# A change to a kernel

A Trainium2 kernel in Tile. Each change is traced through the code before it is run; then its result is given, and at the end why.

## The inputs

From the reference program:

~~~python
D_MODEL = 1024
BATCH = 1
SEQ = 256
DEPTH = 2
F32 = jnp.float32
MEM_LEN = 256
HEAD_DIM = 64
BLOCK = 128
SWA_HEADS = 8
SWA_KV_HEADS = 2
WINDOW = 128
S5_WIDTH = 512
S5_GROUP = 16
S5_GROUPS = S5_WIDTH // S5_GROUP
S5_STATE = 64
CONV_WIDTH = 512
CONV_K = 31
DIFF_HEADS = 4
DIFF_V_DIM = 2 * HEAD_DIM
CROSS_HEADS = 4
CROSS_HEAD_DIM = 128
CROSS_WIDTH = CROSS_HEADS * CROSS_HEAD_DIM
FFN_DIM = 2816
N_BRANCHES = 4
A_Q = SWA_HEADS * HEAD_DIM
A_KV = SWA_KV_HEADS * HEAD_DIM
D_QK = DIFF_HEADS * 2 * HEAD_DIM
D_V = DIFF_HEADS * DIFF_V_DIM
CONV_IN = 2 * CONV_WIDTH
GATE_COLS = N_BRANCHES * D_MODEL
MIX_IN = A_Q + 2 * A_KV + 2 * D_QK + D_V + S5_WIDTH + CONV_IN + GATE_COLS
MIX_SPLITS = (A_Q, A_Q + A_KV, A_Q + 2 * A_KV, A_Q + 2 * A_KV + D_QK, A_Q + 2 * A_KV + 2 * D_QK, A_Q + 2 * A_KV + 2 * D_QK + D_V, A_Q + 2 * A_KV + 2 * D_QK + D_V + S5_WIDTH, A_Q + 2 * A_KV + 2 * D_QK + D_V + S5_WIDTH + CONV_IN)
DEEPNORM_ALPHA = (2.0 * DEPTH) ** 0.25
~~~

The reference program's inputs, by name, type and shape:

~~~text
x: float32 [1, 256, 1024]
mem: float32 [1, 256, 1024]
ffn1_w_in: float32 [2, 1024, 5632]
ffn1_w_out: float32 [2, 2816, 1024]
ffn1_ln_g: float32 [2, 1024]
ffn1_ln_b: float32 [2, 1024]
mix_w_in: float32 [2, 1024, 7936]
swa_sinks: float32 [2, 8]
swa_proj: float32 [2, 512, 1024]
s5_a_re: float32 [2, 32, 64]
s5_a_im: float32 [2, 32, 64]
s5_log_step: float32 [2, 32]
s5_b_re: float32 [2, 32, 64, 16]
s5_b_im: float32 [2, 32, 64, 16]
s5_c_re: float32 [2, 32, 16, 64]
s5_c_im: float32 [2, 32, 16, 64]
s5_d: float32 [2, 512]
s5_glu_w: float32 [2, 512, 512]
s5_glu_b: float32 [2, 512]
s5_proj: float32 [2, 512, 1024]
conv_w: float32 [2, 31, 512]
conv_b: float32 [2, 512]
conv_ln_g: float32 [2, 512]
conv_ln_b: float32 [2, 512]
conv_proj: float32 [2, 512, 1024]
diff_lq1: float32 [2, 64]
diff_lk1: float32 [2, 64]
diff_lq2: float32 [2, 64]
diff_lk2: float32 [2, 64]
diff_norm_g: float32 [2, 128]
diff_proj: float32 [2, 512, 1024]
mix_w_out: float32 [2, 1024, 1024]
mix_ln_g: float32 [2, 1024]
mix_ln_b: float32 [2, 1024]
mem_ln_g: float32 [1024]
mem_ln_b: float32 [1024]
cross_wq: float32 [2, 1024, 512]
cross_wkv: float32 [2, 1024, 1024]
cross_wo: float32 [2, 512, 1024]
cross_ln_g: float32 [2, 1024]
cross_ln_b: float32 [2, 1024]
ffn2_w_in: float32 [2, 1024, 5632]
ffn2_w_out: float32 [2, 2816, 1024]
ffn2_ln_g: float32 [2, 1024]
ffn2_ln_b: float32 [2, 1024]
~~~

## The kernel

This version passes the check below. Parts that the changes do not touch are left out, as marked.

~~~python
import math
from contextlib import ExitStack
import concourse.bass as bass
import concourse.tile as tile
from concourse import mybir
from concourse._compat import with_exitstack
F32 = mybir.dt.float32
F32R = mybir.dt.float32r
I32 = mybir.dt.int32
BF16 = mybir.dt.bfloat16
AF = mybir.ActivationFunctionType
ALU = mybir.AluOpType
AX = mybir.AxisListType
P = 128
D = 1024
SEQ = 256
DEPTH = 2
FFN = 2816
ALPHA = (2.0 * DEPTH) ** 0.25
EPS = 1e-5
NEG = -1e30
GELU_C = math.sqrt(2.0 / math.pi)
C_AQ, C_AK, C_DQ, C_DK, C_DV, C_SU, C_CU, C_GL = 0, 512, 768, 1280, 1792, 2304, 2816, 3840
NRAW = 3
CAP_FFN = 10
CAP_MIX = 6
CAP_MIX_END = 14
N4 = 35
N2 = 12
POOL_CONV = (3,)
SLIP = 0.0
FILL = 5.0
class Half:
    def __init__(self, hi, lo, n):
        self.h = hi.rearrange("p (k n) -> p k n", n=n)
        self.l = lo.rearrange("p (k n) -> p k n", n=n)
class Weights:
    def __init__(self, nc, V, S, raw_pool, new_tile, units):
        self.V, self.S = V, S
        self.nc, self.raw_pool, self.new_tile, self.units = nc, raw_pool, new_tile, units
        self.n_dma = self.n_split = self.n_taken = self.n_freed = 0
        self.raw, self.ready = {}, {}
        self.cap = CAP_FFN
        self.hold = False
    def _dma(self, parts=1):
        u = self.n_dma
        key, ap, k, n = self.units[u]
        t = self.raw_pool.tile([P, 2048], F32, tag="raw", name="raw")
# ... lines 49 to 58 left out
        self.raw[u] = t
        self.n_dma += 1
    def _split(self):
        i = self.n_split
        u, h = divmod(i, 2)
        while self.n_dma <= u:
            self._dma()
        src = self.raw[u][:, h * 1024:(h + 1) * 1024]
        hi, lo = self.new_tile(F32R), self.new_tile(F32R)
        self.S.copy(out=hi, in_=src)
        self.V.tensor_tensor(out=lo, in0=src, in1=hi.bitcast(F32), op=ALU.subtract)
        self.ready[i] = Half(hi, lo, self.units[u][3])
        self.n_split += 1
    def pump(self, n=1):
        while n > 0 and not self.hold and self.n_split < 2 * len(self.units) and self.n_split - self.n_freed < self.cap:
            self._split()
            n -= 1
        while self.n_dma < len(self.units) and 2 * (self.n_dma - NRAW + 1) <= self.n_split:
            self._dma()
    def take(self, key):
        i = self.n_taken
        if i >= self.n_split:
            self._split()
        self.pump()
        assert self.units[i // 2][0] == key, (self.units[i // 2][0], key)
        self.n_taken += 1
        return self.ready.pop(i)
    def free(self, n=1):
        self.n_freed += n
        self.pump()
class Pace:
    COST = {"pe": (0.0, 0.00042), "dve": (0.07, 0.00104), "act": (0.03, 0.00093), "pool": (0.1, 0.0022)}
    AHEAD = 6.0
    def __init__(self):
        self.t = dict.fromkeys(self.COST, 0.0)
        self.ready = {}
        self.last = 0.0
    def wrap(self, eng, name):
        return Paced(self, eng, name)
    def issue(self, name, op, out, ins):
        n = math.prod(out.shape[1:])
        if name == "pe":
            n *= 2 if op == "transpose" else 4 if ins[0].dtype == F32 else 1
        start = max(self.t[name], self.t["pe"] - self.AHEAD)
        for x in ins:
            for k in self.parts(x):
                e, t = self.ready.get(k, (name, 0.0))
                if e != "pe" or name != "pe":
                    start = max(start, t + (0.12 if e == name else 0.2))
        c0, c1 = self.COST[name]
        end = self.t[name] = start + c0 + c1 * n
        for k in self.parts(out):
            self.ready[k] = name, end
        self.last = max(self.last, end)
    def parts(self, x):
        size = 1 + sum((n - 1) * abs(st) for st, n in list(x.ap)[1:])
        o = x.offset % max(1, list(x.ap)[0][0])
        return [(x.tensor.name, i) for i in range(o // 128, (o + size - 1) // 128 + 1)]
class Paced:
    def __init__(self, pace, eng, name):
        self.pace, self.eng, self.name = pace, eng, name
    def __getattr__(self, op):
        f = getattr(self.eng, op)
        def emit(*a, **k):
            aps = [x for x in list(a) + [v for n, v in k.items() if n not in ("out", "accum_out")] if hasattr(x, "tensor")]
            out = k["out"] if "out" in k else aps.pop(0)
            if "dma" not in op:
                self.pace.issue(self.name, op, out, aps)
            return f(*a, **k)
        return emit
@with_exitstack
def hybrid_decoder_kernel(ctx: ExitStack, tc: tile.TileContext, io, dbg=None, depth=DEPTH):
    nc = tc.nc
    V, S, G, T = nc.vector, nc.scalar, nc.gpsimd, nc.tensor
    out = io["out"]
    if dbg and "_pe" in dbg:
        T = dbg["_pe"](T)
    pace = Pace()
    est = pace.t
    T, V, S, G = (pace.wrap(e, n) for e, n in ((T, "pe"), (V, "dve"), (S, "act"), (G, "pool")))
    def mark(name):
        if dbg and "_mark" in dbg:
            dbg["_mark"](name)
    const = ctx.enter_context(tc.tile_pool(name="const", bufs=1))
    raw_pool = ctx.enter_context(tc.tile_pool(name="raw", bufs=NRAW))
    p4 = ctx.enter_context(tc.tile_pool(name="p4", bufs=N4))
    p2 = ctx.enter_context(tc.tile_pool(name="p2", bufs=N2))
    small = ctx.enter_context(tc.tile_pool(name="small", bufs=24))
    psum = ctx.enter_context(tc.tile_pool(name="psum", bufs=8, space=bass.MemoryType.PSUM))
    dram = ctx.enter_context(tc.tile_pool(name="dram", bufs=1, space=bass.MemoryType.DRAM))
    ctx.enter_context(tc.manual_schedule())
    def ps():
        return psum.tile([P, 512], F32, tag="b", name="b")
    def t4(dt=F32):
        return p4.tile([P, 1024], dt, tag="s4", name="s4")
    def t2(dt=F32):
        return p2.tile([P, 512], dt, tag="s2", name="s2")
    def sm(n=16):
        return small.tile([P, 32], F32, tag="sm", name="sm")[:, 0:n]
    def dump(name, ap):
        if dbg is not None and name in dbg:
            nc.sync.dma_start(out=dbg[name], in_=ap)
    def mm3(o, lh, ll, rh, rl, start, stop, skip=False):
        T.matmul(o, lh, rh, start=start, stop=False, skip_group_check=skip)
        T.matmul(o, lh, rl, start=False, stop=False, skip_group_check=skip)
        T.matmul(o, ll, rh, start=False, stop=stop, skip_group_check=skip)
    def mm(o, lhsT, rhs, start=True, stop=True, skip=False):
        T.matmul(o, lhsT, rhs, start=start, stop=stop, skip_group_check=skip)
    def tt(eng, o, a, b, op):
        eng.tensor_tensor(out=o, in0=a, in1=b, op=op)
    def stt(o, a, s, b, op0, op1):
        V.scalar_tensor_tensor(out=o, in0=a, scalar=s, in1=b, op0=op0, op1=op1)
    def ts(eng, o, a, s1, s2, op0, op1):
        eng.tensor_scalar(out=o, in0=a, scalar1=s1, scalar2=s2, op0=op0, op1=op1)
    def w_cols(key, ap, c0):
        rows = ap.shape[0]
        return [(key, ap[r:r + 512, c0:c0 + 512].rearrange("(k p) n -> p k n", p=P), 4, 512) for r in range(0, rows, 512)]
    def w_256(key, ap, c0):
        return [(key, ap[:, c0:c0 + 256].rearrange("(k p) n -> p k n", p=P), 8, 256)]
    def w_rows(key, ap, r0):
        return [(key, ap[r0:r0 + 256, :].rearrange("(k p) n -> p k n", p=P), 2, 1024)]
    def ffn_units(w_in, w_out):
        u = w_cols("gate0", w_in, 0) + w_cols("up0", w_in, FFN)
        u += w_256("gate", w_in, 512) + w_256("up", w_in, FFN + 512)
        u += w_rows("out", w_out, 0) + w_rows("out", w_out, 256)
        for s in range(3, 11):
            u += w_256("gate", w_in, s * 256) + w_256("up", w_in, FFN + s * 256)
            if s < 9:
                u += w_rows("out", w_out, (s - 1) * 256)
        for s in range(8, 11):
            u += w_rows("out", w_out, s * 256)
        return u
    MIX_ORDER = (3, 0, "swa_proj", 1, "glu", "diff_proj", "s5_proj", 2, "conv_proj")
# ... lines 192 to 214 left out
    W = Weights(nc, V, S, raw_pool, t4, units)
# ... lines 216 to 224 left out
    ident = const.tile([P, P], F32, name="ident")
    G.iota(iota[:, 0:P], pattern=[[1, P]], base=0, channel_multiplier=-1, allow_small_or_imprecise_dtypes=True)
    G.tensor_scalar(out=ident, in0=iota[:, 0:P], scalar1=0.0, scalar2=1.0, op0=ALU.is_equal, op1=ALU.mult)
    mhalf = const.tile([P, 8], F32, name="mhalf")
    G.memset(mhalf, -0.5)
    def bcast_rows(dst, row):
        nc.sync.dma_start(out=dst, in_=row.partition_broadcast(P))
    def transpose_blocks(src, nb):
        b = ps()
        for i in range(nb):
            T.transpose(b[:, i * P:(i + 1) * P], src[:, i * P:(i + 1) * P], ident)
        return b
    def split_psum(b, hi, lo, scale=None):
        if scale is None:
            S.copy(out=hi, in_=b)
            tt(V, lo, b, hi.bitcast(F32), ALU.subtract)
        else:
            S.activation(out=hi, in_=b, func=AF.Copy if isinstance(scale, float) else AF.Identity, scale=scale)
            stt(lo, b, scale, hi.bitcast(F32), ALU.mult, ALU.subtract)
    def new_T():
        return [[t4(F32R), t4(F32R)], [t4(F32R), t4(F32R)]]
    def emit_T(xc, xT, c):
        for h in range(2):
            b = transpose_blocks(xc[:, h * 512:(h + 1) * 512], 4)
            hi, lo = (xT[s][h].rearrange("p (k t) -> p k t", t=SEQ)[:, :, c * P:(c + 1) * P] for s in range(2))
            split_psum(b.rearrange("p (k t) -> p k t", t=P), hi, lo)
    def xs(xT, s, kc, c=None):
        t = xT[s][kc // 4][:, (kc % 4) * SEQ:(kc % 4 + 1) * SEQ]
        return t if c is None else t[:, c * P:(c + 1) * P]
    def rstd(r, var, eps):
        n = r.shape[1]
        V.tensor_scalar(out=r, in0=var, scalar1=eps, scalar2=None, op0=ALU.add)
        tt(G, r, r, mhalf[:, 0:n], ALU.pow)
    class Norm:
        def __init__(self, z, g, b, eps):
            self.z, self.g, self.b, self.eps = z, g, b, eps
            self.st, self.mv, self.r = sm(12), sm(2), sm(1)
        def half(self, h, bank=None, f=None):
            s = slice(h * 512, (h + 1) * 512)
            if bank is not None:
                stt(self.z[:, s], bank, f, self.z[:, s], ALU.mult, ALU.add)
            V.bn_stats(out=self.st[:, h * 6:(h + 1) * 6], in_=self.z[:, s])
        def scale(self):
            V.bn_aggr(out=self.mv, in_=self.st)
            V.tensor_scalar(out=self.r, in0=self.mv[:, 1:2], scalar1=self.eps, scalar2=None, op0=ALU.add)
            tt(G, self.r, self.r, mhalf[:, 0:1], ALU.pow)
        def apply(self, h):
            s = slice(h * 512, (h + 1) * 512)
            stt(self.z[:, s], self.z[:, s], self.mv[:, 0:1], self.g[:, s], ALU.subtract, ALU.mult)
            stt(self.z[:, s], self.z[:, s], self.r, self.b[:, s], ALU.mult, ALU.add)
        def finish(self, pump):
            self.scale()
            if pump:
                W.pump()
            self.apply(0)
            self.apply(1)
    def block_norm(xc, g, b):
        return Norm(xc, g, b, EPS / (ALPHA * ALPHA))
    def load_ln(g_row, b_row):
        g, b = t4(), t4()
        bcast_rows(g, g_row)
        bcast_rows(b, b_row)
        return g, b
    lanes, ready = {}, {}
    gens, fill = [], []
    clock = [0]
    def lane(name, tasks):
        lanes[name] = list(tasks)
    def run_task(name, q):
        _, key, f = q.pop(0)
        pace.last = 0.0
        wait = f() or 0.0
        ready[name, key] = pace.last + 0.2 + wait
    def tick():
        clock[0] += 1
        W.pump()
        for g in list(gens):
            if next(g, None) is None:
                gens.remove(g)
        for name, q in lanes.items():
            if q and q[0][0] <= clock[0] and ready.get((name, q[0][1]), 0.0) <= est["pe"] + SLIP:
                run_task(name, q)
        while fill and est["dve"] < est["pe"] + FILL:
            fill.pop(0)()
    def ensure(name):
        q = lanes.get(name, [])
        while q:
            run_task(name, q)
    def prod_tok(keys, xT, nk, before_c1=None, done=None):
        hv = {}
        banks = [[None, None] for _ in keys]
        for c in range(2):
            for i, key in enumerate(keys):
                b = ps()
                for kc in range(nk):
                    if before_c1 and c == 0 and i == len(keys) - 1 and kc == nk - 4:
                        before_c1()
                    if c == 0 and kc % 2 == 0:
                        hv[i, kc // 2] = W.take(key)
                    w = hv[i, kc // 2]
                    if before_c1 and c == 0 and i == 0:
                        mm(b, xs(xT, 0, kc, c), w.h[:, kc % 2], kc == 0, False)
                        mm(b, xs(xT, 0, kc, c), w.l[:, kc % 2], False, False)
                        if kc == nk - 1:
                            for k in range(nk):
                                mm(b, xs(xT, 1, k, c), hv[i, k // 2].h[:, k % 2], False, k == nk - 1)
                    else:
                        mm3(b, xs(xT, 0, kc, c), xs(xT, 1, kc, c), w.h[:, kc % 2], w.l[:, kc % 2], kc == 0, kc == nk - 1)
                    if c == 1 and kc % 2 == 1:
                        W.free()
                    if kc % 4 == 3:
                        tick()
                banks[i][c] = b
                if done:
                    done(i, c, b)
        return banks
    def prod_feat(key, xT, nk, mid=None):
        banks = [ps(), ps()]
        for kh in range(nk // 2):
            if mid and kh == nk // 2 - 1:
                mid()
            w = W.take(key)
            for m in range(4):
                o = banks[m // 2][:, (m % 2) * SEQ:(m % 2 + 1) * SEQ]
                for k in range(2):
                    kc = kh * 2 + k
                    mm3(o, w.h[:, k, m * P:(m + 1) * P], w.l[:, k, m * P:(m + 1) * P], xs(xT, 0, kc), xs(xT, 1, kc), kc == 0 and m % 2 == 0, kc == nk - 1, skip=True)
            W.free()
            tick()
        return banks
    def ffn(xT, x, ln, before_c1, after_start=None, res=None, cap_end=CAP_FFN):
        gb, ub = prod_tok(("gate0", "up0"), xT, 8, before_c1)
        th = []
        for c in range(2):
            t = t2()
            S.activation(out=t, in_=gb[c], func=AF.Tanh, scale=0.5)
            stt(t, t, 1.0, gb[c], ALU.add, ALU.mult)
# ... lines 362 to 382 left out
        def step_mid(bk):
            t, hi, lo = t2(), t2(F32R), t2(F32R)
            S.activation(out=t, in_=bk[0], func=AF.Tanh, scale=0.5)
            stt(t, t, 1.0, bk[0], ALU.add, ALU.mult)
            tt(V, t, t, bk[1], ALU.mult)
            S.copy(out=hi, in_=t)
            tt(V, lo, t, hi.bitcast(F32), ALU.subtract)
            return hi.rearrange("p (f t) -> p f t", t=SEQ), lo.rearrange("p (f t) -> p f t", t=SEQ)
# ... lines 391 to 393 left out
        def out_mm(w, gT, f, c, h):
            mm3(acc[c][h], gT[0][:, f, c * P:(c + 1) * P], gT[1][:, f, c * P:(c + 1) * P],
                w.h[:, 0, h * 512:(h + 1) * 512], w.l[:, 0, h * 512:(h + 1) * 512], done[c][h] == 0, done[c][h] == n_f - 1)
            done[c][h] += 1
        def step_out(gT, nf):
            for f in range(nf):
                w = W.take("out")
                for c in range(2):
                    for h in range(2):
                        out_mm(w, gT, f, c, h)
                W.free()
                tick()
        g0 = (t4(F32R).rearrange("p (f t) -> p f t", t=SEQ), t4(F32R).rearrange("p (f t) -> p f t", t=SEQ))
        def start_T():
            for c in range(2):
                b = transpose_blocks(th[c], 4)
                split_psum(b.rearrange("p (f t) -> p f t", t=P), g0[0][:, :, c * P:(c + 1) * P], g0[1][:, :, c * P:(c + 1) * P])
# ... lines 411 to 415 left out
        for s in range(3, 11):
            pend.append(step_mid(step_in()))
            if s < 9:
                step_out(pend.pop(0), 2)
            if s == 9:
                w_ln = load_ln(*ln)
        ws = [(W.take("out"), W.take("out")) for _ in pend]
        W.cap = cap_end
        for c in range(2):
            nm = block_norm(x[c], *w_ln)
            for h in range(2):
                for i, (w2, gT) in enumerate(zip(ws, pend)):
                    if c == 1 and h == 1 and i == 2 and res is not False:
                        emit_T(x[0], res, 0)
                    for f in range(2):
                        out_mm(w2[f], gT, f, c, h)
                nm.half(h, acc[c][h], 0.25 / ALPHA)
                if c == 0 or h == 0:
                    tick()
            if c == 1:
                W.free(6)
            nm.finish(c == 1)
            if c == 0 and res is None:
                res = new_T()
        W.cap = CAP_FFN
        return x, res
    memD = [[dram.tile([P, 1024], F32, name=f"memT{s}{h}") for h in range(2)] for s in range(2)]
    def mem_norm():
        W.cap = CAP_FFN - 2
        g, b = load_ln(io["mem_ln_g"], io["mem_ln_b"])
        mem = [t4(), t4()]
        for c in range(2):
            nc.sync.dma_start(out=mem[c], in_=m_in[0, c])
        for _ in range(3):
# ... lines 450 to 468 left out
        W.cap = CAP_FFN
    memT = []
    def mem_load():
        mT = new_T()
        for s in range(2):
            for h in range(2):
                nc.sync.dma_start(out=mT[s][h].bitcast(F32), in_=memD[s][h])
        memT.append(mT)
    def cross(l, xT, x, before_c1):
        mT = memT.pop()
        W.cap = CAP_FFN
        kb = prod_feat("kv", mT, 8, before_c1)
        kT = t4()
        for m in range(2):
            S.copy(out=kT[:, m * 512:(m + 1) * 512], in_=kb[m])
        qb = prod_tok(("wq",), xT, 8)[0]
        sc = 1.0 / math.sqrt(128.0)
        e_all, qTs, sbs = [], [], []
        def q_copy(c):
            q = t2()
            if c:
                V.tensor_copy(out=q, in_=qb[c])
            else:
                S.copy(out=q, in_=qb[c])
            return q
        def q_trans(c):
            b = transpose_blocks(qs[c], 4)
            qT = t2()
            if c:
                V.tensor_copy(out=qT, in_=b)
            else:
                S.copy(out=qT, in_=b)
            qTs.append(qT)
        def scores(c):
            e = t4()
            mx, sums = sm(4), sm(4)
            sb = [ps(), ps()]
            for h in range(4):
                mm(sb[h // 2][:, (h % 2) * 256:(h % 2 + 1) * 256], qTs[c][:, h * P:(h + 1) * P], kT[:, h * 256:(h + 1) * 256])
            for i in range(2):
                V.tensor_reduce(out=mx[:, 2 * i:2 * i + 2], in_=sb[i].rearrange("p (h k) -> p h k", k=256), axis=AX.X, op=ALU.max)
# ... lines 510 to 517 left out
            tt(V, e3, e3, r.unsqueeze(2).to_broadcast([P, 4, 256]), ALU.mult)
            e_all.append(e)
        v = t4()
        hv = [W.take("kv") for _ in range(4)]
        def v_half(b, c, k0, k1):
            for kc in range(k0, k1):
                w = hv[kc // 2]
                mm3(b, xs(mT, 0, kc, c), xs(mT, 1, kc, c), w.h[:, kc % 2], w.l[:, kc % 2], kc == 0, kc == 7)
                if c == 1 and kc % 2 == 1:
                    W.free()
            tick()
        W.hold = True
        qs = [q_copy(0), q_copy(1)]
        q_trans(0)
        vb = [ps(), ps()]
        v_half(vb[0], 0, 0, 4)
        q_trans(1)
        scores(0)
        v_half(vb[0], 0, 4, 8)
        S.copy(out=v[:, 0:512], in_=vb[0])
        scores(1)
        v_half(vb[1], 1, 0, 4)
        v_half(vb[1], 1, 4, 8)
        S.copy(out=v[:, 512:1024], in_=vb[1])
        w_ln = load_ln(io["cross_ln_g"][l], io["cross_ln_b"][l])
        oT = (t4(F32R), t4(F32R))
        pTs = {}
        def trans(c):
            pT = pTs[c] = t4()
            for i in range(2):
                b = transpose_blocks(e_all[c][:, i * 512:(i + 1) * 512], 4)
                if i:
                    S.copy(out=pT[:, i * 512:(i + 1) * 512], in_=b)
                else:
                    V.tensor_copy(out=pT[:, i * 512:(i + 1) * 512], in_=b)
        def pv(c):
            pT = pTs[c]
            ob = ps()
            for h in range(4):
                for mt in range(2):
                    mm(ob[:, h * P:(h + 1) * P], v[:, mt * 512 + h * P:mt * 512 + (h + 1) * P],
                       pT[:, (2 * h + mt) * P:(2 * h + mt + 1) * P], mt == 0, mt == 1)
            o3 = [o.rearrange("p (k t) -> p k t", t=SEQ)[:, :, c * P:(c + 1) * P] for o in oT]
            split_psum(ob.rearrange("p (k t) -> p k t", t=P), o3[0], o3[1])
        ws = [[W.take("wo"), W.take("wo")], [W.take("wo"), W.take("wo")]]
        def wo(c, before_end=None):
            nm = block_norm(x[c], *w_ln)
            for h in range(2):
                bk = ps()
                for kc in range(4):
                    if before_end and h == 1 and kc == 3:
                        before_end()
                    w = ws[h][kc // 2]
                    mm3(bk, oT[0][:, kc * SEQ + c * P:kc * SEQ + (c + 1) * P], oT[1][:, kc * SEQ + c * P:kc * SEQ + (c + 1) * P],
                        w.h[:, kc % 2], w.l[:, kc % 2], kc == 0, kc == 3)
                nm.half(h, bk, 1.0 / ALPHA)
                if c == 0 or h == 0:
                    tick()
            if c == 1:
                W.free(4)
            nm.finish(c == 1)
        W.hold = False
        trans(0)
        trans(1)
        pv(0)
        pv(1)
        wo(0)
        res = new_T()
        wo(1, lambda: emit_T(x[0], res, 0))
        return x, res
    NL = DEPTH
    prm = {}
    def load_params():
        rows = t2()[:, 0:P]
        rows2 = t4()[:, 0:512]
        V.memset(rows, 0.0)
        nc.sync.dma_start(out=rows[0:32], in_=io["s5_a_re"].rearrange("l (j a) p -> (l j) (a p)", a=2))
        nc.sync.dma_start(out=rows[32:64], in_=io["s5_a_im"].rearrange("l (j a) p -> (l j) (a p)", a=2))
        nc.sync.dma_start(out=rows[64:66], in_=io["diff_norm_g"])
        ls = sm(2)
        nc.sync.dma_start(out=ls[96:128], in_=io["s5_log_step"].rearrange("l (j a) -> (l j) a", a=2))
        yield 1
        yield 1
        V.tensor_copy(out=rows[96:128].rearrange("q (a p) -> q a p", a=2), in_=ls[96:128].unsqueeze(2).to_broadcast([32, 2, 64]))
# ... lines 602 to 609 left out
        for _ in range(4):
# ... lines 611 to 613 left out
        pa = const.tile([P, P], F32, name="pa")
        V.tensor_copy(out=pa, in_=b[:, 0:P])
# ... lines 616 to 618 left out
        pc = const.tile([P, 4, 72], F32, name="pc")
        V.tensor_copy(out=pc, in_=b[:, 0:288].rearrange("p (m r) -> p m r", m=4))
        ts(V, pc[:, :, 0:62], pc[:, :, 0:62], 0.5, None, ALU.mult, ALU.bypass)
        ts(V, pc[:, :, 64:66], pc[:, :, 64:66], 0.5, None, ALU.mult, ALU.bypass)
        ph = const.tile([P, 4, 4], F32, name="ph")
        ts(V, ph, pc[:, :, 68:72], 0.5, None, ALU.mult, ALU.bypass)
        ng = const.tile([P, 2], F32, name="ng")
# ... lines 626 to 629 left out
        sink = const.tile([P, NL, 8], F32, name="sink")
# ... lines 631 to 638 left out
        V.tensor_reduce(out=sums, in_=pr.rearrange("p i l d -> p (i l) d"), axis=AX.X, op=ALU.add)
        ex = sm(4)
        S.activation(out=ex, in_=sums, func=AF.Exp)
        nlam = const.tile([P, NL], F32, name="nlam")
# ... lines 643 to 647 left out
    def make_biases():
        biasA = const.tile([P, 8, 256], BF16, name="biasA")
        biasD = const.tile([P, 4, 256], BF16, name="biasD")
# ... lines 651 to 661 left out
        mask = const.tile([P, 12], F32, name="mask")
# ... lines 663 to 665 left out
        V.tensor_scalar(out=it, in0=it, scalar1=4, scalar2=None, op0=ALU.logical_shift_right)
        V.tensor_copy(out=v, in_=it)
# ... lines 668 to 673 left out
    def s5_scalars():
# ... lines 675 to 677 left out
        keep = const.tile([P, 5, 32], F32, name="s5k")
        n_ = [0]
        def w():
            n_[0] += 1
            return work[:, n_[0] - 1]
# ... lines 683 to 746 left out
        V.reciprocal(out=den, in_=den)
# ... lines 748 to 756 left out
        pw = const.tile([P, 8, 2, 32], F32, name="pw")
        V.tensor_copy(out=pw[:, 0, 0], in_=ct)
        V.tensor_copy(out=pw[:, 0, 1], in_=st_)
# ... lines 760 to 767 left out
        m4 = const.tile([P, 32], F32, name="m4")
# ... lines 769 to 771 left out
    def cmul(o, a, b, conj, tmp, eng=None):
        e = eng or V
        m0, m1 = tmp
        tt(e, m0, a[0], b[0], ALU.mult)
        tt(e, m1, a[1], b[1], ALU.mult)
        tt(e, o[0], m0, m1, ALU.add if conj else ALU.subtract)
        tt(e, m0, a[1], b[0], ALU.mult)
        tt(e, m1, a[0], b[1], ALU.mult)
        tt(e, o[1], m0, m1, ALU.subtract if conj else ALU.add)
    s5_raw = {}
    def s5_load(l):
        bn = t2()
        bv = [bn[:, i * 256:(i + 1) * 256].rearrange("p (j c) -> p j c", j=16) for i in range(2)]
        cn = [t2(), t2()]
        for i, n in enumerate(("s5_b_re", "s5_b_im")):
            nc.sync.dma_start(out=bv[i], in_=io[n][l].rearrange("(j a) p c -> (a p) j c", a=2))
        for t, n in zip(cn, ("s5_c_re", "s5_c_im")):
            src = io[n][l].rearrange("(q g) c p -> (g c) q p", q=4)
            for a in range(2):
                nc.sync.dma_start(out=t.rearrange("p (q a s) -> p q a s", q=4, a=2)[:, :, a], in_=src)
        s5_raw[l] = bv, cn
    def s5_prepare(l, res):
# ... lines 794 to 810 left out
        B = [t4(), t4()]
# ... lines 812 to 825 left out
        E = [t4(), t4()]
# ... lines 827 to 836 left out
        for h in range(2):
            BR = [t4(), t4()]
# ... lines 839 to 850 left out
        res[l] = (E, B4, Ckv, C4v, Kt)
    uD = [dram.tile([512, SEQ], F32, name=f"u{l}") for l in range(DEPTH)]
    yD = [dram.tile([512, SEQ], F32, name=f"y{l}") for l in range(DEPTH)]
    gpad = const.tile([P, 4, SEQ + 30], F32, name="gpad")
    G.memset(gpad[:, :, 0:30], 0.0)
    def mixer(l, xT, x, before_c1, s5):
# ... lines 857 to 859 left out
        L = {}
        def s5_u():
            nc.scalar.dma_start(out=uD[l].rearrange("(q p) t -> p q t", p=P), in_=u3)
            return 4.0
        def s5_gather():
            U = L["U"] = t4()
            src = uD[l].rearrange("(j g c) (s b) -> g s c j b", g=2, c=16, s=4)
            for g in range(2):
                for s in range(4):
                    r = g * 64 + s * 16
                    nc.scalar.dma_start(out=U[r:r + 16].rearrange("p (j b) -> p j b", j=16), in_=src[g, s])
            return 7.0
        MV, Wm, MT = {}, {}, {}
        def s5_pad(h, i):
            if "E" not in L:
                for g in gens:
                    for _ in g:
                        pass
                gens.clear()
                L.update(zip(("E", "B4", "Ck", "C4", "K"), s5.pop(l)))
            bp = MV[h, i] = t4()
            bv = bp.rearrange("p (j g s c) -> p j g s c", j=8, g=2, s=4)
            for g in range(2):
                S.activation(out=bv[:, :, g], in_=L["B4"][i][:, :, 8 * h:8 * h + 8].rearrange("p s j c -> p j s c"), func=AF.Identity, scale=mask[:, 8 + g:9 + g])
        def s5_mv(h, i):
            bp, mv = MV[h, i], t4()
            for u in range(2):
                b = transpose_blocks(bp[:, u * 512:(u + 1) * 512], 4)
                S.copy(out=mv[:, u * 512:(u + 1) * 512], in_=b)
            MV[h, i] = mv
        def s5_w(h):
            hs = slice(8 * h, 8 * h + 8)
            for i in range(2):
                Wm[h, i] = t4()
            for i, g in ((i, g) for i in range(2) for g in range(2)):
                wv = Wm[h, i].rearrange("p (j g s c) -> p j g s c", j=8, g=2, s=4)
                m = mask[:, 8 + g:9 + g]
                S.activation(out=wv[:, :, g, 0:3], in_=L["Ck"][i][:, 1:4, hs].rearrange("p s j c -> p j s c"), func=AF.Identity, scale=m)
                S.activation(out=wv[:, :, g, 3], in_=L["C4"][i][:, hs], func=AF.Identity, scale=m)
        def s5_mt(h):
            MT[h] = t4()
            mv = MT[h].rearrange("p (j g c) -> p j g c", j=8, g=2)
            kv = L["K"][:, h * 512:(h + 1) * 512].rearrange("p (j c) -> p j c", j=8)
            for g in range(2):
                S.activation(out=mv[:, :, g], in_=kv, func=AF.Identity, scale=mask[:, 4 * g:4 * g + 1])
                for s in range(1, 4):
                    o = mv[:, :, g, 16 * s:64]
                    stt(o, kv[:, :, 0:64 - 16 * s], mask[:, 4 * g + s:4 * g + s + 1], o, ALU.mult, ALU.add)
        def s5_in(h):
            U = L["U"]
# ... lines 910 to 931 left out
        def s5_state(h):
# ... lines 933 to 937 left out
            X = [x_[:, hs].rearrange("p (j b) -> p j b", j=8) for x_ in L["X"]]
# ... lines 939 to 947 left out
        def s5_out(h):
            U, X = L["U"], L["X"]
            yb = ps()
            for j in range(8):
                o = yb[:, j * 64:(j + 1) * 64]
                c = slice((8 * h + j) * 64, (8 * h + j + 1) * 64)
                mm(o, MT[h][:, j * P:(j + 1) * P], U[:, c], True, False)
                mm(o, Wm[h, 0][:, j * P:(j + 1) * P], X[0][:, c], False, False)
                mm(o, Wm[h, 1][:, j * P:(j + 1) * P], X[1][:, c], False, True)
            if h == 0:
                L["Y"] = t4()
            S.copy(out=L["Y"][:, h * 512:(h + 1) * 512], in_=yb)
        def s5_scatter():
            Y = L.pop("Y")
            dst = yD[l].rearrange("(j g c) (s b) -> g s c j b", g=2, c=16, s=4)
            for g in range(2):
                for s in range(4):
                    r = g * 64 + s * 16
                    nc.scalar.dma_start(out=dst[g, s], in_=Y[r:r + 16].rearrange("p (j b) -> p j b", j=16))
            return 7.0
        def s5_y():
            yT = L["yT"] = t4()
            nc.scalar.dma_start(out=yT.rearrange("p (q t) -> p q t", q=4), in_=yD[l].rearrange("(q p) t -> p q t", p=P))
            return 6.0
# ... lines 972 to 996 left out
        W.cap = CAP_MIX
# ... lines 998 to 1025 left out
        c3 = t4().rearrange("p (m t) -> p m t", m=4)
        def conv_taps(m, k0, k1):
            for k in range(k0, k1):
                w = pc[:, m, l * 31 + k:l * 31 + k + 1]
                src = gpad[:, m, k:k + SEQ]
                if m in POOL_CONV:
                    if k == 0:
                        ts(G, c3[:, m], src, w, pc[:, m, 62 + l:63 + l], ALU.mult, ALU.add)
                    else:
                        t = t2()[:, 0:SEQ]
                        ts(G, t, src, w, 0.0, ALU.mult, ALU.add)
                        tt(G, c3[:, m], c3[:, m], t, ALU.add)
                elif k == 0:
                    ts(V, c3[:, m], src, w, pc[:, m, 62 + l:63 + l], ALU.mult, ALU.add)
                else:
                    stt(c3[:, m], src, w, c3[:, m], ALU.mult, ALU.add)
# ... lines 1042 to 1055 left out
        def conv_act():
            hT = L["hT"] = (t4(F32R), t4(F32R))
            for i in range(2):
                b = ps()
                for m in range(2):
                    for c in range(2):
                        T.transpose(b[:, m * SEQ + c * P:m * SEQ + (c + 1) * P], cn[c][:, (2 * i + m) * P:(2 * i + m + 1) * P], ident)
                t, y = t2(), t2()
                for m in range(2):
                    mm_ = 2 * i + m
# ... lines 1066 to 1068 left out
                stt(y, t, 1.0, y, ALU.add, ALU.mult)
                s = slice(i * 512, (i + 1) * 512)
                S.copy(out=hT[0][:, s], in_=y)
                tt(V, hT[1][:, s], y, hT[0][:, s].bitcast(F32), ALU.subtract)
        for k in range(31):
            for m in range(4):
                fill.append(lambda m=m, k=k: conv_taps(m, k, k + 1))
        mark("akv")
        kb = ps()
        for h in range(2):
            w = W.take("kv")
            for m in range(2):
                for k in range(4):
                    kc = 4 * h + k
                    mm3(kb[:, m * SEQ:(m + 1) * SEQ], w.h[:, k, m * P:(m + 1) * P], w.l[:, k, m * P:(m + 1) * P],
                        xs(xT, 0, kc), xs(xT, 1, kc), kc == 0 and m == 0, kc == 7, skip=True)
            W.free()
            tick()
        akv = t2()
        S.copy(out=akv, in_=kb)
        akT = akv[:, 0:SEQ]
        aqb = prod_feat("aq", xT, 8)
# ... lines 1091 to 1094 left out
        S.copy(out=av, in_=b[:, 0:SEQ].rearrange("p (c d) -> p c d", c=2))
# ... lines 1096 to 1130 left out
        def transposed(e0, e1, n):
            o0, o1 = t2(), t4()
            b = transpose_blocks(e0, n)
            S.copy(out=o0[:, 0:n * P], in_=b[:, 0:n * P])
            for i in range(n // 2):
                b = transpose_blocks(e1[:, i * 512:(i + 1) * 512], 4)
                S.copy(out=o1[:, i * 512:(i + 1) * 512], in_=b)
            return o0, o1
        biasA, biasD = prm["biasA"], prm["biasD"]
        osb, dosb = [], []
        def swa_scores(t, c):
            head = lambda r: (r // 2) * 4 + 2 * t + r % 2
            scores(("a", t), c, lambda r, c: aq3[64 * (r // 2):64 * (r // 2) + 64, 2 * t + r % 2, c * P:(c + 1) * P],
                   lambda r, s: akT[64 * (r // 2):64 * (r // 2) + 64, s], lambda r: biasA[:, head(r)])
        def swa_soft(t):
            snk = prm["sink"][:, l].rearrange("p (g u i) -> p g u i", g=2, u=2)[:, :, t]
            s4 = sm(4)
            V.tensor_copy(out=s4.rearrange("p (g i) -> p g i", g=2), in_=snk)
            att["a", t] = softmax(("a", t), s4)[0:3]
        def swa_trans(t):
            e0, e1, r = att["a", t]
            att["a", t] = (*transposed(e0, e1, 4), r)
        def halves(o):
            if not o:
                t = t4()
                o.extend([t[:, 0:512], t[:, 512:1024]])
            return o
# ... lines 1158 to 1173 left out
        def swa_end():
            aoT = L["aoT"] = (t4(F32R), t4(F32R))
            for c in range(2):
                b = transpose_blocks(osb[c], 4)
                o3 = [o.rearrange("p (k t) -> p k t", t=SEQ)[:, :, c * P:(c + 1) * P] for o in aoT]
                split_psum(b.rearrange("p (k t) -> p k t", t=P), o3[0], o3[1])
        def attention_lane(name, scores, soft, trans, pv, end):
            o = [(scores, 0, 1), (scores, 0, 0), (soft, 0), (scores, 1, 1), (scores, 1, 0), (trans, 0), (soft, 1), (pv, 0), (trans, 1), (pv, 1)]
            lane(name, [(0, ("s", t) if f is scores else t, lambda f=f, t=t, k=k: f(t, *k)) for f, t, *k in o] + [(0, 1, end)])
# ... lines 1183 to 1191 left out
        def diff_scores(t, c):
            hd = lambda r: 2 * t + r % 2
            scores(("d", t), c, lambda r, c: dq3[64 * (r // 2):64 * (r // 2) + 64, hd(r), c * P:(c + 1) * P],
                   lambda r, s: dk3[64 * (r // 2):64 * (r // 2) + 64, hd(r), s], lambda r: biasD[:, hd(r)])
# ... lines 1196 to 1208 left out
        def diff_trans(t):
            e0, e1, ra = att["d", t]
            att["d", t] = (*transposed(e0, e1, 2), ra)
# ... lines 1212 to 1232 left out
        def diff_end():
            doT = L["doT"] = (t4(F32R), t4(F32R))
            for c in range(2):
                b = transpose_blocks(dosb[c], 4)
                o3 = [o.rearrange("p (k t) -> p k t", t=SEQ)[:, :, c * P:(c + 1) * P] for o in doT]
                split_psum(b.rearrange("p (k t) -> p k t", t=P), o3[0], o3[1], scale=prm["ng"][:, l:l + 1])
        attention_lane("diff", diff_scores, diff_soft, diff_trans, diff_pv, diff_end)
        merged = []
        def gate(br):
            if br not in gates:
                gates[br] = [t4(), t4()]
            gs = gates[br]
            for h in range(1 if br == 3 else 0, 2):
                bk = prod_tok(("gl",), xT, 8)[0]
                for c in range(2):
                    S.activation(out=gs[c][:, h * 512:(h + 1) * 512], in_=bk[c], func=AF.Tanh, scale=0.5)
        def project(key, oT, br, first=False):
            gs = gates.pop(br)
            if first:
                merged.extend([t4(), t4()])
            oT2 = [[oT[0]], [oT[1]]]
            for h in range(2):
                bk = prod_tok((key,), oT2, 4)[0]
                s = slice(h * 512, (h + 1) * 512)
                for c in range(2):
                    if first:
                        stt(merged[c][:, s], gs[c][:, s], 1.0, bk[c], ALU.add, ALU.mult)
                    else:
                        stt(gs[c][:, s], gs[c][:, s], 1.0, bk[c], ALU.add, ALU.mult)
                        tt(G, merged[c][:, s], merged[c][:, s], gs[c][:, s], ALU.add)
# ... lines 1263 to 1277 left out
        for kh in range(2):
# ... lines 1279 to 1287 left out
        for i in range(2):
# ... lines 1289 to 1295 left out
            hi, lo = (o[:, s].rearrange("p (q b s) -> p q s b", q=2, s=4) for o in sT)
            S.copy(out=hi, in_=tv)
            tt(V, lo, tv, hi.bitcast(F32), ALU.subtract)
        mark("proj d")
        ensure("diff")
        dump(f"diff{l}", L["doT"][0].bitcast(F32))
        project("diff_proj", L["doT"], 3)
        dump(f"s5o{l}", sT[0].bitcast(F32))
        project("s5_proj", sT, 1)
        mark("gate c")
        while fill:
            fill.pop(0)()
        lane("conv", [(0, 0, conv_norm), (0, 0, conv_act)])
        ready["conv", 0] = max(est["dve"], est["pool"]) + 0.4
        gate(2)
        mark("proj c")
        ensure("conv")
        dump(f"conv{l}", L["hT"][0].bitcast(F32))
        w_ln = load_ln(io["mix_ln_g"][l], io["mix_ln_b"][l])
        mem_load()
        gs = gates.pop(2)
        mT = new_T()
        def merge_last(h, c, b):
            if h == 0 and c == 1:
                emit_T(merged[0], mT, 0)
            s = slice(h * 512, (h + 1) * 512)
            stt(gs[c][:, s], gs[c][:, s], 1.0, b, ALU.add, ALU.mult)
            tt(V, merged[c][:, s], merged[c][:, s], gs[c][:, s], ALU.add)
        prod_tok(("conv_proj", "conv_proj"), [[L["hT"][0]], [L["hT"][1]]], 4, None, merge_last)
        dump(f"merged{l}", merged[0])
        mark("mix out")
        W.cap = CAP_MIX_END
        hv = {}
        for c in range(2):
            nm = block_norm(x[c], *w_ln)
            for h in range(2):
                b = ps()
                for kc in range(8):
                    if c == 0 and kc % 2 == 0:
                        hv[h, kc // 2] = W.take("mix_out")
                    if c == 0 and h == 0 and kc == 4:
                        emit_T(merged[1], mT, 1)
                    if c == 1 and h == 1 and kc == 6:
                        emit_T(x[0], res, 0)
                    w = hv[h, kc // 2]
                    mm3(b, xs(mT, 0, kc, c), xs(mT, 1, kc, c), w.h[:, kc % 2], w.l[:, kc % 2], kc == 0, kc == 7)
                    if kc % 4 == 3 and not (c == 1 and h == 1):
                        tick()
                nm.half(h, b, 0.5 / ALPHA)
            if c == 1:
                W.free(8)
            nm.finish(c == 1)
            if c == 0:
                res = new_T()
        return x, res
    xT = new_T()
    emit_T(x[0], xT, 0)
    def prepare(l):
        s5_load(l)
        if l == 0:
            make_biases()
            yield from load_params()
        else:
            for _ in range(6):
                yield 1
        yield from s5_prepare(l, s5)
    s5 = {}
    for l in range(depth):
        mark(f"ffn1 {l}")
        x, nT = ffn(xT, x, (io["ffn1_ln_g"][l], io["ffn1_ln_b"][l]), lambda: emit_T(x[1], xT, 1), prepare(l))
        xT = nT
        dump(f"ffn1_{l}", x[0])
        mark(f"mixer {l}")
        x, nT = mixer(l, xT, x, lambda: emit_T(x[1], xT, 1), s5)
        xT = nT
        dump(f"mix_{l}", x[0])
        mark(f"cross {l}")
        x, nT = cross(l, xT, x, lambda: emit_T(x[1], xT, 1))
        xT = nT
        dump(f"cross_{l}", x[0])
        last = l == depth - 1
        mark(f"ffn2 {l}")
        x, nT = ffn(xT, x, (io["ffn2_ln_g"][l], io["ffn2_ln_b"][l]), lambda: emit_T(x[1], xT, 1), res=False if last else None, cap_end=CAP_FFN + 2)
        xT = nT
        dump(f"ffn2_{l}", x[0])
    o = out.rearrange("b (c p) d -> b c p d", p=P)
    for c in range(2):
        for h in range(2):
            nc.sync.dma_start(out=o[0, c, :, h * 512:(h + 1) * 512], in_=x[c][:, h * 512:(h + 1) * 512])
_INS = ['x', 'mem', 'ffn1_w_in', 'ffn1_w_out', 'ffn1_ln_g', 'ffn1_ln_b', 'mix_w_in', 'swa_sinks', 'swa_proj',
# ... lines 1386 to 1389 left out
        'cross_wq', 'cross_wkv', 'cross_wo', 'cross_ln_g', 'cross_ln_b',
        'ffn2_w_in', 'ffn2_w_out', 'ffn2_ln_g', 'ffn2_ln_b']
_OUTS = [((1, 256, 1024), 'float32')]
def kernel(**inputs):
# ... lines 1394 to 1399 left out
    arrays, io = {}, {}
    for name in _INS:
        a = _np.ascontiguousarray(inputs[name])
        arrays[f"in_{name}_dram"] = a
        io[name] = nc.dram_tensor(f"in_{name}_dram", a.shape, _mybir.dt.from_np(a.dtype), kind="ExternalInput").ap()
    io["out"] = nc.dram_tensor("out_0_dram", _OUTS[0][0], _mybir.dt.float32, kind="ExternalOutput").ap()
# ... lines 1406 to 1410 left out
~~~

## The check

Each version is built for the chip and then run in the instruction-level simulator with its race detector on. The run must end, and the outputs must be finite and agree with the reference within bounds. A version can fail by a data race, a semaphore race, a deadlock, NaN or inf, wrong values, a read of memory that it has not written, or a refusal by the build. The simulator fills memory that was never written with NaN and refuses most reads of bytes that still belong to an earlier tile. Tile gives a tile its slot at its first write; tiles of one tag take their slots in the order in which the code first writes them, while other ready work may be reordered; a deadlock over slots is found when the kernel is built.

## Change 1, to the kernel above

~~~diff
--- before.py
+++ after.py
@@ -95,7 +95,7 @@
         self.last = 0.0
     def wrap(self, eng, name):
         return Paced(self, eng, name)
-    def issue(self, name, op, out, ins):
+    def issue(self, name, op, out, ins, accum):
         n = math.prod(out.shape[1:])
         if name == "pe":
             n *= 2 if op == "transpose" else 4 if ins[0].dtype == F32 else 1
@@ -106,6 +106,8 @@
                 if e != "pe" or name != "pe":
                     start = max(start, t + (0.12 if e == name else 0.2))
         c0, c1 = self.COST[name]
+        if accum and name == "act":
+            c0 += 0.23
         end = self.t[name] = start + c0 + c1 * n
         for k in self.parts(out):
             self.ready[k] = name, end
@@ -123,7 +125,7 @@
             aps = [x for x in list(a) + [v for n, v in k.items() if n not in ("out", "accum_out")] if hasattr(x, "tensor")]
             out = k["out"] if "out" in k else aps.pop(0)
             if "dma" not in op:
-                self.pace.issue(self.name, op, out, aps)
+                self.pace.issue(self.name, op, out, aps, "accum_out" in k)
             return f(*a, **k)
         return emit
 @with_exitstack
@@ -243,8 +245,8 @@
             stt(lo, b, scale, hi.bitcast(F32), ALU.mult, ALU.subtract)
     def new_T():
         return [[t4(F32R), t4(F32R)], [t4(F32R), t4(F32R)]]
-    def emit_T(xc, xT, c):
-        for h in range(2):
+    def emit_T(xc, xT, c, halves=(0, 1)):
+        for h in halves:
             b = transpose_blocks(xc[:, h * 512:(h + 1) * 512], 4)
             hi, lo = (xT[s][h].rearrange("p (k t) -> p k t", t=SEQ)[:, :, c * P:(c + 1) * P] for s in range(2))
             split_psum(b.rearrange("p (k t) -> p k t", t=P), hi, lo)
@@ -317,8 +319,8 @@
             for i, key in enumerate(keys):
                 b = ps()
                 for kc in range(nk):
-                    if before_c1 and c == 0 and i == len(keys) - 1 and kc == nk - 4:
-                        before_c1()
+                    if before_c1 and c == 0 and i == len(keys) - 1 and kc in (nk - 5, nk - 2):
+                        before_c1((0,) if kc == nk - 5 else (1,))
                     if c == 0 and kc % 2 == 0:
                         hv[i, kc // 2] = W.take(key)
                     w = hv[i, kc // 2]
@@ -341,8 +343,8 @@
     def prod_feat(key, xT, nk, mid=None):
         banks = [ps(), ps()]
         for kh in range(nk // 2):
-            if mid and kh == nk // 2 - 1:
-                mid()
+            if mid and kh >= nk // 2 - 2:
+                mid((kh - nk // 2 + 2,))
             w = W.take(key)
             for m in range(4):
                 o = banks[m // 2][:, (m % 2) * SEQ:(m % 2 + 1) * SEQ]
@@ -425,9 +427,9 @@
             nm = block_norm(x[c], *w_ln)
             for h in range(2):
                 for i, (w2, gT) in enumerate(zip(ws, pend)):
-                    if c == 1 and h == 1 and i == 2 and res is not False:
-                        emit_T(x[0], res, 0)
                     for f in range(2):
+                        if c == 1 and h == 1 and f == 1 and i > 0 and res is not False:
+                            emit_T(x[0], res, 0, (i - 1,))
                         out_mm(w2[f], gT, f, c, h)
                 nm.half(h, acc[c][h], 0.25 / ALPHA)
                 if c == 0 or h == 0:
@@ -565,8 +567,8 @@
             for h in range(2):
                 bk = ps()
                 for kc in range(4):
-                    if before_end and h == 1 and kc == 3:
-                        before_end()
+                    if before_end and h == 1 and kc in (1, 3):
+                        before_end((kc // 2,))
                     w = ws[h][kc // 2]
                     mm3(bk, oT[0][:, kc * SEQ + c * P:kc * SEQ + (c + 1) * P], oT[1][:, kc * SEQ + c * P:kc * SEQ + (c + 1) * P],
                         w.h[:, kc % 2], w.l[:, kc % 2], kc == 0, kc == 3)
@@ -583,7 +585,7 @@
         pv(1)
         wo(0)
         res = new_T()
-        wo(1, lambda: emit_T(x[0], res, 0))
+        wo(1, lambda hs: emit_T(x[0], res, 0, hs))
         return x, res
     NL = DEPTH
     prm = {}
@@ -1333,10 +1335,10 @@
                 for kc in range(8):
                     if c == 0 and kc % 2 == 0:
                         hv[h, kc // 2] = W.take("mix_out")
-                    if c == 0 and h == 0 and kc == 4:
-                        emit_T(merged[1], mT, 1)
-                    if c == 1 and h == 1 and kc == 6:
-                        emit_T(x[0], res, 0)
+                    if c == 0 and h == 1 and kc in (2, 4):
+                        emit_T(merged[1], mT, 1, (kc // 2 - 1,))
+                    if c == 1 and h == 1 and kc in (5, 7):
+                        emit_T(x[0], res, 0, (kc // 2 - 2,))
                     w = hv[h, kc // 2]
                     mm3(b, xs(mT, 0, kc, c), xs(mT, 1, kc, c), w.h[:, kc % 2], w.l[:, kc % 2], kc == 0, kc == 7)
                     if kc % 4 == 3 and not (c == 1 and h == 1):
@@ -1362,20 +1364,20 @@
     s5 = {}
     for l in range(depth):
         mark(f"ffn1 {l}")
-        x, nT = ffn(xT, x, (io["ffn1_ln_g"][l], io["ffn1_ln_b"][l]), lambda: emit_T(x[1], xT, 1), prepare(l))
+        x, nT = ffn(xT, x, (io["ffn1_ln_g"][l], io["ffn1_ln_b"][l]), lambda hs: emit_T(x[1], xT, 1, hs), prepare(l))
         xT = nT
         dump(f"ffn1_{l}", x[0])
         mark(f"mixer {l}")
-        x, nT = mixer(l, xT, x, lambda: emit_T(x[1], xT, 1), s5)
+        x, nT = mixer(l, xT, x, lambda hs: emit_T(x[1], xT, 1, hs), s5)
         xT = nT
         dump(f"mix_{l}", x[0])
         mark(f"cross {l}")
-        x, nT = cross(l, xT, x, lambda: emit_T(x[1], xT, 1))
+        x, nT = cross(l, xT, x, lambda hs: emit_T(x[1], xT, 1, hs))
         xT = nT
         dump(f"cross_{l}", x[0])
         last = l == depth - 1
         mark(f"ffn2 {l}")
-        x, nT = ffn(xT, x, (io["ffn2_ln_g"][l], io["ffn2_ln_b"][l]), lambda: emit_T(x[1], xT, 1), res=False if last else None, cap_end=CAP_FFN + 2)
+        x, nT = ffn(xT, x, (io["ffn2_ln_g"][l], io["ffn2_ln_b"][l]), lambda hs: emit_T(x[1], xT, 1, hs), res=False if last else None, cap_end=CAP_FFN + 2)
         xT = nT
         dump(f"ffn2_{l}", x[0])
     o = out.rearrange("b (c p) d -> b c p d", p=P)
~~~

### Trace

1. The diff, in order.
   - `issue` takes `accum` and adds 0.23 to an ACT estimate. It touches only the Python estimates.
   - `emit` passes `"accum_out" in k` to it.
   - `emit_T` takes `halves`; per half it touches one `ps()` bank, and `xT[0][h]`, `xT[1][h]` (tag s4).
   - `prod_tok` calls `before_c1` at kc = nk-5 and nk-2 with one half each.
   - `prod_feat` calls `mid` at the last two kh.
   - The end of `ffn` emits one half of `x[0]` at i = 1 and i = 2, f = 1.
   - `wo` emits the halves at kc 1 and 3.
   - In mix out, `merged[1]` moves from h 0, kc 4 to h 1, kc 2 and 4. `x[0]` goes at kc 5 and 7.
   - The lambdas take `hs`.

2. Pace. `accum` is a bool and `c0` is a local float. The estimates steer `tick` and `fill`, so they may move lane work, but by themselves they write no device memory. Every `issue` caller printed is `emit`, which passes five arguments.

3. `prod_tok`, nk = 8: kc 3 gives `(0,)`, kc 6 gives `(1,)`, both at c = 0 and the last key. Matmuls there read `xs(xT, s, kc, 0)`, columns 0:128 of each 256-column chunk. The emission writes columns 128:256, first read at c = 1, after both calls. The transposes use their own bank, so the open group in `b` keeps its bits. Closed.

4. `prod_feat`, nk = 8: kh 2 gives `(0,)`, kh 3 gives `(1,)`. In `cross` its operand is `mT`, while the callback writes `xT`, first read by `prod_tok(("wq",), xT, 8)` afterwards. Both halves are there by then.

5. The end of `ffn`: `W.free(6)` against `ws` of pairs gives three entries in `pend`, so i runs 0, 1, 2. i = 1, f = 1 gives half 0; i = 2, f = 1 gives half 1. `res` is created at the end of c = 0. Both halves are written once, and `res is not False` still guards the last layer. The callback in `wo`: kc 1 gives 0, kc 3 gives 1. Every half is covered.

6. Mix out, values. `merged[1]` at h 1: kc 2 gives half 0, kc 4 gives half 1. The c = 0 matmuls read only `xs(mT, ..., 0)`, written whole by `merge_last`. The c = 1 reads come later. `x[0]`: 5//2-2 = 0, 7//2-2 = 1. The data are right if the instructions can run.

7. Does the later place for `merged[1]` fit the slots of s4? The pool has `N4 = 35`. `_split` takes two s4 tiles: `hi` written by `S.copy`, `lo` by `V.tensor_tensor`. Under `CAP_MIX = 6`, `conv_proj` frees its four halves, each with a pump, so 6 splits stand ahead, all of `mix_out`. Then `W.cap = CAP_MIX_END`, 14. Splits through c = 0:
   - h 0: take kc 0: 7; kc 2: 8; tick after kc 3: 9; take kc 4: 10; kc 6: 11; tick after kc 7: 12.
   - h 1: take kc 0: 13; kc 2: 14, the cap.

   No weight tile is released in c = 0, because each of the eight `mix_out` halves is read again at c = 1.

8. Other s4 tiles alive there: `mT` 4, the memory tiles from `mem_load` 4 (written before, read in `cross`), `w_ln` 2, and `merged[1]` 1 until its transposes are done. That is 11. The lines that allocate `x` are left out; if it is in s4, add 2.
   - Old emission point: 10 splits, 20 + 11 = 31 (33 with `x`). It fits within 35.
   - New point: 14 splits, 28 + 11 = 39 (41). It does not fit.
   - Even without `x`, 12 splits fill 24 + 11 = 35, so `hi` of split 13, at h 1 kc 0, finds no slot.

9. How did the old code get past 35 at all, since it also reaches 28 weight tiles in c = 0? After `merged[1]` was emitted, PE could go on through c = 0 h 1 and c = 1 h 0 with no further help from ACT or V. A tile's slot goes free with its last reader, not with `W.free`, so the end of c = 1 h 0 returns the 8 tiles of `hv[0, *]`. Splits 13 and 14 may wait for that. At the `x[0]` emission the total is 20 + 4 + 4 + 2 + 4 for `res` = 34, or 36 with `x` if all four `mT` tiles are counted. The latter overshoots by one.

10. Correction to that 36: at c = 1, h 1, kc 6 the first `mT` half, chunks kc 0 to 3, has had its last reader, so `mT[0][0]` and `mT[1][0]` are free and the total is 34. The old count closes either way.

11. Can the new order do the same? What could free a slot for split 13?
   - `hv[0, *]` needs c = 1, h 0, which reads `xs(mT, ., kc, 1)`.
   - Those columns are written by `split_psum` (`S.copy`, then V) in the `emit_T(merged[1], ...)` calls at h 1, kc 2 and 4.
   - Those ACT and V instructions stand after splits 13 and 14 in code, under `tc.manual_schedule()`. The Trainium skill states that the ScalarE and VectorE queues are strict FIFO, so a waiting split holds them back.
   - `merged[1]` goes free only after its transposes, written after split 14 too. PE may run them, since their bank needs no s4 slot. That gives at most 1 slot, while splits 13 and 14 need 4 beyond the 12 already there.
   - `w_ln`, `mT` and the memory tiles have later readers; `x` is held throughout.

   With that one slot and no `x`: 34 held, `hi` of 13 takes the 35th, and `lo` of 13 has none. So V waits for `hv[0, *]`, which waits on PE at c = 1, which waits on V's `lo` in `split_psum`. The cycle is closed.

12. Does a smaller start count save it? Each `W.free()` in `conv_proj` pumps one split back, and ticks top up, so 6 is kept. Even from 5, 13 splits plus 10 tiles is 36. Lines left out of `_dma` hold the load from DRAM and do not change the s4 count.

13. Weighing. The moved data and halves are right everywhere, and no race or PSUM sharing shows. The move of `merged[1]` behind splits 13 and 14 makes a slot cycle in mix out of layer 0, independent of timing. The doubt left is whether the builder may lift the emission's copies past a split that waits for a slot; explicit manual scheduling speaks against it. The forecast is a deadlock over s4 slots, found at build.

Verdict before the run: it deadlocks (chance of passing: 9 in 100).

### Result

The version deadlocked.

~~~text
DeadlockException: Deadlock detected!
Tile s4_5189 (needed by I-5191, InstTensorTensor from kernel.py::129) is waiting for a slot of tag 's4' (without tag= or offset=, a tile's tag is its name) of pool 'p4' (bufs=35); all of that tag's slots are held by s4_4978, s4_4979, s4_4988, s4_4989, s4_5026, s4_5027, s4_5030, s4_5031, s4_5032, s4_5033, s4_5038, s4_5039, s4_5040, s4_5041, s4_5079, s4_5080, s4_5089, s4_5090, s4_5118, s4_5119, s4_5128, s4_5129, s4_5140, s4_5141, s4_5150, s4_5151, s4_5162, s4_5163, s4_5166, s4_5167, s4_5178, s4_5179, s4_5188, s4_77, s4_78.
Tile raw_5192 (needed by I-5193, InstDMACopy from kernel.py::58) is waiting for a slot of tag 'raw' (without tag= or offset=, a tile's tag is its name) of pool 'raw' (bufs=3); all of that tag's slots are held by raw_5132, raw_5154, raw_5170.
If the tiles on a line above must be live at the same time, raise bufs= for their tag or give some of them another tag.
  line 1408, in kernel: with _tile.TileContext(nc) as tc:
~~~

## Trying a fix

Step 11 found this cycle. The 35 holders include `s4_77` and `s4_78`, likely `x`, so it bites one split earlier: `s4_5188` and `s4_5189` are likely `hi` and `lo` of split 12, at the tick ending h 0. The fix puts both `merged[1]` emissions ahead of that split.

~~~diff
--- before.py
+++ after.py
@@ -1336,5 +1336,5 @@
                     if c == 0 and kc % 2 == 0:
                         hv[h, kc // 2] = W.take("mix_out")
-                    if c == 0 and h == 1 and kc in (2, 4):
+                    if c == 0 and h == 0 and kc in (2, 4):
                         emit_T(merged[1], mT, 1, (kc // 2 - 1,))
                     if c == 1 and h == 1 and kc in (5, 7):
~~~

At h 0, kc 4 ten splits hold 20 tiles; `x`, `w_ln`, the memory tiles, `mT` and `merged[1]` add 13, so 33 of 35 slots are used. Splits 12 to 14 may then wait for `hv[0, *]`, since nothing behind them feeds c = 1. The `x[0]` halves peak near 34. The remaining risk is a second fault in the mixer of layer 1 or another split emission that this one hid, which seems small. Chance of passing: 90 in 100.

The patched version passed the check.

The run confirms the cure; the patched version was not run on a chip. It gives up the later place for `merged[1]`: half 0 now stands at h 0, kc 2, even before the old kc 4, but the halves stay split. The forecast's "nothing behind them feeds c = 1" is too wide: the norm of `x[0]`, transposed at h 1, stands behind them. Only c = 1, h 0 needs nothing from there. The forecast's "peak near 34" is too high: by c = 1, h 1, kc 5 the first two `mix_out` halves of h 1 have also had their last readers, so each `x[0]` emission needs at most 28 slots with `x` counted. Counting `x` in s4 rests on left-out lines.

## Why change 1 failed

A split may wait for a slot only if no instruction behind it on the same engine feeds the readers that free the slot. The rule comes from the manual schedule together with the in-order ScalarE and VectorE queues. Before the change the copies of `merged[1]` stood ahead of the first split that had to wait, so PE could finish c = 1, h 0 and release the weight tiles with no further help from those engines.

The raw tile is likely a consequence, since its buffers wait for the same stalled splits.

On a chip. The build stops while the instructions are being ordered, so no program exists and nothing reaches a chip.

The trace in hindsight. The verdict was right. Step 11 decided it: the split waits for weight tiles whose last readers need copies queued behind that split.

Steps 8 and 11 stop at the wrong split. Step 8 says "so `hi` of split 13, at h 1 kc 0, finds no slot", and step 11 says "`lo` of 13 has none". Both leave `x` out. With it held and `merged[1]` gone, 12 others plus 23 weight tiles fill 35, and the `lo` of split 12 waits, at the tick that step 7 counted. Step 13 carries splits 13 and 14 into its conclusion, but the emission's place behind split 12 was already enough.

Step 9 says "Splits 13 and 14 may wait for that"; by the same count split 12 waits in the old kernel too, and in the patched version, which passed. Steps 9 and 10 also count too many weight tiles at the old `x[0]` emission: before kc 6 of c = 1, h 1 three halves of `hv[1, *]` have had their last readers, so 14 weight tiles are held, not 20, and the total with `x` is 28, not 36 or 34.

The result bears out two early tiles, likely `x`, in s4, and shows that the builder did not lift the copies.

To carry over. When a transpose with its ScalarE and VectorE copies moves later past weight splits, count the pool's tiles at each split in between, and check whether the slot that a split waits for is freed only by readers of those copies.
